# A change to a kernel

A Trainium2 kernel in raw Bass. Each change is traced through the code before it is run; then its result is given, and at the end why.

## The inputs

From the reference program:

~~~python
D_MODEL = 1024
BATCH = 1
SEQ = 1024
DEPTH = 2
GRID_W = 64
CTX_LEN = 256
HEAD_DIM = 64
NA_HEADS = 6
NA_WIN_ROWS = 8
NA_WIN_COLS = 16
GQA_HEADS = 6
GQA_KV_HEADS = 2
Q_BLOCK = 128
ROPE_THETA = 10000.0
HG_HEADS = 4
HG_CHUNK = 64
LB_FLOOR = 1e-30
WA = NA_HEADS * HEAD_DIM
WB = GQA_HEADS * HEAD_DIM
WKV = GQA_KV_HEADS * HEAD_DIM
WC = HG_HEADS * HEAD_DIM
MIX_WIDTH = WA + WB + WC
COL_LAYOUT = (('a_k', WA), ('a_v', WA), ('b_k', WKV), ('b_v', WKV), ('c_f', WC), ('c_b', WC), ('c_i', WC),
              ('a_q', WA), ('b_q', WB), ('c_q', WC), ('c_g', WC))
KEY_SIDE_COLS = 2 * WA + 2 * WKV + 3 * WC
IN_COLS = KEY_SIDE_COLS + WA + WB + 2 * WC
D_FF = 2816
CONV_W = 3
N_MOD = 6
DEEPNORM_ALPHA = (2.0 * DEPTH) ** 0.25
DEEPNORM_BETA = (8.0 * DEPTH) ** -0.25
LN_EPS = 1e-6
RMS_EPS = 1e-6
kernel_name = 'hybrid_natten_gqa_hgrn2_dit_block'
_drawn_inputs = setup_inputs
def setup_inputs(seed: int = 0) -> dict:
    key = jax.random.key(seed)
    ks = jax.random.split(key, 21)
    def nrm(k, shape, scale):
        return jax.random.normal(k, shape, jnp.float32) * scale
    D = D_MODEL
    return {
        'x': nrm(ks[0], (BATCH, SEQ, D), 1.0),
        'c': nrm(ks[1], (BATCH, D), 1.0),
        'ctx': nrm(ks[2], (BATCH, CTX_LEN, D), 1.0),
        'c_ctx': nrm(ks[3], (D,), 1.0),
        'w_ada': nrm(ks[4], (DEPTH, D, N_MOD * D), 0.5 * D ** -0.5),
        'b_ada': nrm(ks[5], (DEPTH, N_MOD * D), 0.02),
        'w_in': nrm(ks[6], (DEPTH, D, IN_COLS), D ** -0.5),
        'w_out': nrm(ks[7], (DEPTH, MIX_WIDTH, D), DEEPNORM_BETA * MIX_WIDTH ** -0.5),
        'na_rpb': nrm(ks[8], (DEPTH, NA_HEADS, 2 * NA_WIN_ROWS - 1, 2 * NA_WIN_COLS - 1), 0.1),
        'q_norm': 1.0 + nrm(ks[9], (DEPTH, HEAD_DIM), 0.02),
        'k_norm': 1.0 + nrm(ks[10], (DEPTH, HEAD_DIM), 0.02),
        'hg_lower_bound': 1.0 + nrm(ks[11], (DEPTH, 2, WC), 0.1),
        'hg_norm': 1.0 + nrm(ks[12], (DEPTH, HEAD_DIM), 0.02),
        'ln1_g': 1.0 + nrm(ks[13], (DEPTH, D), 0.02),
        'ln1_b': nrm(ks[14], (DEPTH, D), 0.02),
        'w_up': nrm(ks[15], (DEPTH, D, 2 * D_FF), D ** -0.5),
        'conv_w': nrm(ks[16], (DEPTH, CONV_W, 2 * D_FF), CONV_W ** -0.5),
        'conv_b': nrm(ks[17], (DEPTH, 2 * D_FF), 0.02),
        'w_down': nrm(ks[18], (DEPTH, D_FF, D), DEEPNORM_BETA * D_FF ** -0.5),
        'ln2_g': 1.0 + nrm(ks[19], (DEPTH, D), 0.02),
        'ln2_b': nrm(ks[20], (DEPTH, D), 0.02),
    }
def setup_inputs(seed=0):
    import zlib
    import numpy as np
    out = dict(_drawn_inputs(seed))
    spreads = {}
    factors = {'ctx': 6.899,
     'c_ctx': 3.063,
     'b_ada': 5.545,
     'na_rpb': 64.0,
     'q_norm': 23.527,
     'k_norm': 21.982,
     'hg_lower_bound': 8.0,
     'hg_norm': 51.434,
     'conv_b': 8.0}
    for name, (base, spread) in spreads.items():
        noise = np.random.default_rng([zlib.crc32(name.encode()), seed]).standard_normal(out[name].shape)
        drawn = base * np.exp(spread * noise) if base else spread * noise
        out[name] = jnp.asarray(drawn.astype(out[name].dtype))
    for name, factor in factors.items():
        out[name] = (out[name] * factor).astype(out[name].dtype)
    return out
~~~

## The kernel

This version passes the check below. Parts that the changes do not touch are left out, as marked.

~~~python
from contextlib import ExitStack
import concourse.bass as bass
from concourse import mybir
P = 128
D = 1024
KT = D // P
LAT, CTX = 1024, 256
T = LAT + CTX
NT, NTL = T // P, LAT // P
DEPTH = 2
GRID_W, ROWS = 64, LAT // 64
WIN_R, WIN_C = 8, 16
# ... lines 13 to 15 left out
FT = D_FF // P
NPAIR = FT // 2
N_MOD = 6
# ... lines 19 to 25 left out
GROUPS = [(0, 512), (512, 512), (1024, 256)]
# ... lines 27 to 31 left out
STRIP_W = 8
NEAR_W = 3 * STRIP_W
def strips(p):
    first, last = max(p - 1, 0), min(p + 1, NTL - 1)
# ... lines 36 to 53 left out
N_ROWS = 7 * DEPTH + 9
# ... lines 55 to 58 left out
def late_tiles(l):
    parts = [(l, 2 * D, N_MOD * D)] + [(l + 1, 0, 2 * D)] * (l < DEPTH - 1)
    return [(m, a) for m, first, end in parts for a in range(first, end, ADA_LATE_W)]
N_EARLY = (8, 0)
O_ORDER = [0, 1, 4, 5, 2, 3, 6, 7]
def n_late(l):
    return sum(len(late_tiles(m)) for m in range(l + 1))
def q_tiles(l):
    return NT if l < DEPTH - 1 else NTL
# ... lines 68 to 77 left out
def pieces(nq):
    return [(0, 512, 0), (512, 512, 0)] + [(1024, 256, 1)] * (nq == NT)
# ... lines 80 to 89 left out
    def on(self, instruction, by=1):
# ... lines 91 to 95 left out
def turn_blocks(unit):
    p = query_tile(unit)
    if unit[0] == "A":
        if p >= NTL:
            return [[0, 1]]
        return [[0, 1], [2, 3]] if strips(p)[1] == 2 else [[0, 1, 2], [3, 4]]
# ... lines 102 to 110 stand in the diff
            nq = q_tiles(l)
            for r in range(3):
                for name in "kvq":
                    self.gemm(("in", l, COL["a_" + name] + P * r), ("A", l, r, name))
# ... lines 115 to 117 left out
            for what, name in B_STEPS:
                if what == "gemm":
                    self.gemm(("in", l, B_PARTS[name]), ("B", l, name))
# ... lines 121 to 124 left out
            for name, col in C_PARTS:
                self.gemm(("in", l, col), ("C", l, name))
# ... lines 127 to 137 left out
            for m in range(KT):
                self.gemm(("out", l, m), ("W", l, m))
            self.broadcasts(2 * l, 2)
            for i in range(NPAIR + 1):
                if i < NPAIR:
                    for f in (2 * i, 2 * i + 1):
                        for half in range(2):
                            self.gemm(("up", l, f, half), ("F", l, f, half))
                if i:
                    for q in range(2):
                        self.gemm(("down", l, i - 1, q), *[("Y", l, i - 1, m) for m in range(4 * q, 4 * q + 4)])
            if l < DEPTH - 1:
# ... lines 150 to 159 left out
    def slot(self, *key):
        assert key not in self.use, key
        self.use[key] = len(self.use)
    def gemm(self, tile, *uses):
# ... lines 164 to 170 stand in the diff
        for i in range(NT):
            e["stat"].append(("h", 0, i))
            e["xh"].append(("h", 0, i))
        for l in range(DEPTH):
# ... lines 175 to 186 left out
        for st, (l, _) in enumerate(STAGES):
            e["corr"] += [(st, k, n) for k in range(KT) for n in range(len(pieces(q_tiles(l))))]
# ... lines 189 to 191 left out
def build(nc, x, c, ctx, c_ctx, w_ada, b_ada, w_in, w_out, na_rpb, q_norm, k_norm, hg_lower_bound, hg_norm,
          ln1_g, ln1_b, w_up, conv_w, conv_b, w_down, ln2_g, ln2_b,
          identity, reverse_columns, rotate_halves, swap_heads, head_means, level_masks, rope_cos, rope_sin, window_mask, out, dump=None):
    plan = Plan()
    events = plan.events()
# ... lines 197 to 200 left out
    with ExitStack() as stack:
# ... lines 202 to 204 left out
        psum = stack.enter_context(nc.psum_tensor("psum", [P, 8, 512], F32))
# ... lines 206 to 213 left out
        H, O, W = 0, 8 * KT * T, 12 * KT * T
        G = W + 6 * KT * P * 4
        C = G + 51200
        h_hi = place("h_hi", [KT, T], H, F32R)
        h_lo = place("h_lo", [KT, T], H + 4 * KT * T, F32R)
        o_chan = place("o_chan", [KT, T], O)
        y_chan = place("y_chan", [KT, T], O)
# ... lines 221 to 291 left out
        S = mod_rows
# ... lines 293 to 317 left out
        b_sin = g("b_sin", [LAT], 5 * T + LAT)
        b_tmp = [g(f"b_tmp{n}", [T], (5 + n) * T + 2 * LAT) for n in range(2)]
        b_vt = g("b_vt", [T], 7 * T + 2 * LAT)
# ... lines 321 to 356 left out
        def both_halves(acc, second, many, rows_=slice(0, P)):
            a = acc[rows_]
            return bass.AP(tensor=a.tensor, offset=a.offset, ap=[list(a.ap[0]), [second, 2], [1, many]])
        f_hi = g("f_hi", [2, 2, T], 0, F32R)
        f_lo = g("f_lo", [2, 2, T], 4 * T, F32R)
        f_t = g("f_t", [2, T], 8 * T)
        r_mid = nc.dram_tensor("r_mid", (KT, P, LAT), F32, kind="Internal").ap()
# ... lines 364 to 366 left out
        for name in (
            "const_landed", "rows_landed", "cond_zeroed", "cond_ready", "fold_ready", "mods_rows", "mods_full", "rows_turned", "vec_ready",
            "ada_landed0", "ada_landed1", "ada_landed2", "ada_landed3", "masks_landed", "ada_used", "mods_ready", "late_landed0", "late_landed1",
# ... lines 370 to 376 stand in the diff
            "ln_landed", "mean_ready", "rstd_ready", "xh_ready",
            "x1_ready", "x1_stored0", "x1_stored1",
            "bias_landed", "scores_full0", "scores_full1", "scores_taken0", "scores_taken1", "probs_ready0", "probs_ready1",
            "turn_full0", "turn_full1", "turn_taken0", "turn_taken1", "recip_ready", "shared_bank", "out_ready", "out_taken",
            "khi_ready", "klo_ready", "qhi_ready", "qlo_ready", "sq_ready", "act_headrstd", "headnorm_ready", "rope_ready", "rope_landed",
            "kn_ready", "x_ready", "ko_ready", "el_ready", "by_ready", "d_ready", "state_ready", "o_squared", "hg_rstd", "gated", "o_hi_ready", "h_split",
            "conv_start", "conv_done", "silu_done", "a_whole", "a_hi_ready", "a_ready",
            "pe_step", "act_step", "dve_step", "pool_step", "sp_done",
# ... lines 385 to 398 stand in the diff
            return psum[:].rearrange("p b n -> p (b n)")[:, first:first + T]
        def turn_full(*chunk):
            n = plan.turn[chunk]
            return s[f"turn_full{n % 2}"], n // 2 + 1
        def turn_taken(*chunk):
            n = plan.turn[chunk]
            return s[f"turn_taken{n % 2}"], n // 2 + 1
        def w_loads(tile):
# ... lines 407 to 412 stand in the diff
            n = nth("corr", *piece) - 1
            return s[f"corr_full{n % 2}"], n // 2 + 1
        def corr_taken(*piece):
# ... lines 416 to 425 left out
        def groups(l):
            return GROUPS if q_tiles(l) == NT else GROUPS[:2]
        phases = []
        for l in range(DEPTH):
# ... lines 430 to 448 left out
        def _(sp):
# ... lines 450 to 461 left out
            def load_weights(n):
                kind, l, a, *b = plan.tiles[n]
                dst = w_raw[:, n % 2].rearrange("p (k n) -> p k n", k=2 if kind == "down" else KT)
# ... lines 465 to 467 left out
                if kind == "out":
                    cols = w_out[l][:, P * a:P * a + P]
                    for rows_, at_, first, end in ((slice(0, P), 0, 0, 3), (slice(0, HD), 384, 3, 6),
                                                   (slice(HD, P), 576, 3, 6), (slice(0, P), 768, 6, 8)):
                        many = (rows_.stop - rows_.start) * (end - first)
                        sp.dma_start(dst[rows_, first:end, :],
                                     cols[at_:at_ + many].rearrange("(k p) n -> p k n", k=end - first)).then_inc(landed, 16)
# ... lines 475 to 511 left out
            for l in range(DEPTH):
                for r in range(3):
                    weights_up_to("in", l, COL["a_q"] + P * r)
                    sp.wait_ge(*phase_entered("A", l, r))
                    if r == 0:
                        for qr in range(ROWS):
                            row = ROWS - 1 - qr
                            at_ = 0 if row < ROWS // 2 else GRID_W // 2
# ... lines 520 to 522 left out
                        for qc in range(STRIP_W):
                            col = 2 * STRIP_W - 1 - qc
# ... lines 525 to 563 left out
                for m in range(KT):
                    if m >= 2:
                        weights_up_to("out", l, m)
                        sp.wait_ge(*freed("W", l, m - 2))
                    load_residual(l, m)
                weights_up_to("down", l, NPAIR - 1, 1)
                if l < DEPTH - 1:
                    weights_up_to("in", l + 1, COL["a_v"])
                    for m in range(KT):
                        sp.wait_ge(*freed("Y", l, NPAIR - 1, m))
                        sp.dma_start(r_mid[m], y_chan[:, m, 0:LAT]).then_inc(s["r_stored"], 16)
            sp.wait_ge(*phase_entered("post"))
            ln_in.on(sp.dma_start(n_g[:], spread(ln2_g[DEPTH - 1])), 16)
            ln_in.on(sp.dma_start(n_b[:], spread(ln2_b[DEPTH - 1])), 16)
# ... lines 578 to 583 left out
        def _(pool):
            def split_tile(n):
                pool.wait_ge(s[f"w_landed{n % 2}"], w_counts[n])
                if n >= 2:
                    pool.wait_ge(*full(*plan.tile_last[n - 2]))
# ... lines 589 to 598 left out
            for l in range(DEPTH):
                for n in range(done, plan.tile["in", l, C_PARTS[0][1]] + 1):
                    split_tile(n)
                done = plan.tile["in", l, C_PARTS[0][1]] + 1
                pool.wait_ge(s["khi_ready"], l + 1)
                pool.tensor_tensor(k_lo[:], b_k[:], k_hi[l][:].bitcast(F32), ALU.subtract).then_inc(s["klo_ready"], 1)
                for n in range(done, plan.tile["out", l, 0]):
                    split_tile(n)
                done = plan.tile["out", l, 0]
                decays_by_value(l)
                end = plan.tile["down", l, NPAIR - 1, 1] + 1
# ... lines 610 to 612 left out
        @block.tensor
        def _(pe):
            def wait(token):
# ... lines 616 to 622 stand in the diff
            bank_order = Signal(s["shared_bank"])
            def gemm_step(n, acc, k, parts):
                for j, (w, a) in enumerate(((w_hi, h_hi), (w_hi, h_lo), (w_lo, h_hi))):
                    weight = w[:, n % 2].rearrange("p (k n) -> p k n", k=KT)[:, k]
                    for t0, tn in parts:
                        last = pe.matmul(acc[:, t0:t0 + tn], weight, a[:, k, t0:t0 + tn],
                                         start=(k == 0 and j == 0), stop=(k == KT - 1 and j == 2))
                return last
            def correct(st, k, n):
                nq = q_tiles(STAGES[st][0])
                t0, tn, who = pieces(nq)[n]
# ... lines 634 to 637 left out
                pe.matmul(psum[:, corr_bank(st, k, n), 0:tn], wvec[rows_, who, k // 4, :], rank_rows[rows_, t0:t0 + tn],
                          start=True, stop=True).then_inc(corr_full(st, k, n)[0], 1)
            def normed_gemms(st, tiles, keys):
                nq = q_tiles(STAGES[st][0])
                many = len(pieces(nq))
                parts = GROUPS if nq == NT else GROUPS[:2]
                wait(freed("bc", st, 1))
                for n in range(many):
                    correct(st, 0, n)
                for k in range(-1, KT):
# ... lines 648 to 652 left out
                    for at_, (tile, key) in enumerate(zip(tiles, keys)):
                        if at_ == 1 and many == 3 and k < KT - 2:
# ... lines 655 to 657 left out
                        n = plan.tile[tile]
# ... lines 659 to 661 left out
                        last = gemm_step(n, slot(*key), k, parts)
                        if k == KT - 1:
                            fill(last, *key)
            def setup_rows(st, who):
                wait((s["set_built"], 2 * st + who + 1))
                for kk in range(2):
                    last = turn(psum[:, 6, P * kk:P * kk + P], S[:, P * kk:P * kk + P])
                if who == 0:
# ... lines 670 to 673 left out
            def statistics(st, m):
                wait((s["sq_ready2"], KT * st + m + 1))
                for kind in range(2):
                    src = sq[:, m % 2] if kind else y_chan[:, m]
# ... lines 678 to 683 left out
            def spread_columns(nq, tiles, of, *key):
# ... lines 685 to 687 left out
                fill(last, *key)
# ... lines 689 to 700 left out
            def spread_moments(l):
                nq = q_tiles(l)
                many = len(pieces(nq))
                done = len(pieces(NT)) * 2 * l
                for n in range(2):
                    for j, (t0, tn, _) in enumerate(pieces(nq)):
                        at_ = done + many * n + j
                        if many * n + j >= 2:
                            wait((s["x1b_taken"], at_ - 1))
                        for i in range(t0 // P, (t0 + tn) // P):
                            c_ = stat_place(nq, i)
# ... lines 712 to 722 stand in the diff
                    if k in between:
                        between[k]()
                    if ready:
                        wait(ready(k))
# ... lines 727 to 735 stand in the diff
                turn(psum[:, 6, 224 * l:224 * l + MODS], rows[0:MODS, 5 * l, :], MODS)
                for j in range(4):
# ... lines 738 to 742 left out
            turn(psum[:, 5, 0:2 * DEPTH * 2 * KT], rows[0:2 * DEPTH * 2 * KT, 14, :], 2 * DEPTH * 2 * KT)
            turn(psum[:, 6, 472:478], rows[0:3 * DEPTH, 13, :], 3 * DEPTH).then_inc(s["rows_turned"], 1)
            wait((s["cond_ready"], 1))
            def modulation(group, i, weight, first, last_tile):
                for k in range(KT // 2):
                    for part in range(4):
                        upper, half = divmod(part, 2)
                        last = pe.matmul(psum[32 * part:32 * part + 32, 7, P * group:P * group + P],
                                         cond[:, KT // 2 * upper + k, 30 - 2 * i:62 - 2 * i],
                                         weight(KT // 2 * upper + k)[:, P * half:P * half + P],
# ... lines 753 to 766 left out
            def turn_normed(key):
                wait((s["xh_ready"], nth("xh", *key)))
                wait(before(*key))
                acc = slot(*key)
                for k in range(KT):
                    last = turn(acc[:, P * k:P * k + P], n_xh[:, nth("xh", *key) % 2, P * k:P * k + P])
                return fill(last, *key)
# ... lines 774 to 779 left out
            def turn_probs(unit, head, c):
# ... lines 781 to 783 left out
                n = plan.turn[chunk]
# ... lines 785 to 834 left out
            def phase_a(l, r):
                first = 0
                if l == 0 and r == 0:
                    for k in range(KT):
                        wait((s["first_ready"], k + 1))
                        for name in "kv":
                            tile, key = ("in", l, COL["a_" + name]), ("A", l, r, name)
                            if k == 0:
                                wait((s["w_ready"], plan.tile[tile] + 1))
# ... lines 844 to 856 left out
                wait(freed("A", l, r, "v"))
# ... lines 858 to 862 left out
                def scores(unit):
                    p = unit[3]
                    if p == 0:
                        for name in ("q", "k", "vt"):
                            wait(freed("A", l, r, name))
# ... lines 868 to 870 left out
                    parts = [(0, LAT, CTX)]
# ... lines 872 to 884 left out
            def phase_b(l):
                for what, name in B_STEPS:
                    parts = groups(l) if name[0] == "q" else GROUPS
# ... lines 888 to 892 left out
                    weight = {"ms": means, "rot": rot, "turn": None}[what]
                    if what == "turn":
                        wait(freed("B", l, name))
# ... lines 896 to 898 left out
                    else:
                        wait((s["headnorm_ready"], nth("bn", l, name)))
                        parts = GROUPS[:2]
# ... lines 902 to 911 left out
                def scores(unit):
                    j, i = divmod(unit[2], q_tiles(l))
                    n = nth("split", *unit)
                    if unit[2] == 0:
                        wait((s["klo_ready"], l + 1))
                        wait(freed("B", l, "v", "turn"))
                        wait(freed("B", l, "q2", "rot"))
# ... lines 919 to 921 left out
                    parts = [[(0, 512), (512, 512), (1024, 256)], [(0, 256), (256, 512), (768, 512)]]
                    if i >= NTL:
                        parts = [[(1024, 256)], [(1024, 256)]]
# ... lines 925 to 945 left out
            def phase_c(l):
                nq = q_tiles(l)
                second = halves_at(l)
                def turn_part(name):
                    key = ("C", l, name, "t")
                    wait(freed("C", l, name))
# ... lines 952 to 957 left out
                def late(many):
                    for n in range(first_late + done_late[0], min(first_late + done_late[0] + many, n_late(l))):
                        home, landed, at_ = late_home(n)
                        wait((s[landed], at_))
# ... lines 962 to 987 left out
                def att(n, tile):
                    key = ("C", l, "att", n, tile)
                    if n == 0:
                        wait((s["kn_ready"], nth("kn", l, tile, 1)))
                        wait(freed("C", l, f"q{tile}"))
# ... lines 993 to 996 left out
                    acc = slot(*key)
# ... lines 998 to 1020 left out
                def added(k):
                    tile, way = WAYS[k]
                    key = ("C", l, "D", k)
                    wait(freed("C", l, "kd", k))
                    wait(before(*key))
                    acc = slot(*key)
# ... lines 1027 to 1036 left out
                def outputs(tile, amid={}):
                    key = ("C", l, "out", tile)
                    wait(freed("C", l, "att", len(STEPS), tile))
                    wait((s["state_ready"], 4 * l + 2 * tile + 2))
                    wait(before(*key))
                    acc = slot(*key)
                    def at_(head, c, b):
# ... lines 1044 to 1086 left out
                wait(freed("C", l, "i1", "t"))
# ... lines 1088 to 1100 left out
                outputs(1, amid={2: lambda: mean_squares(0),
                                 4: lambda: fold_modulations(l + 2, 2 if l < DEPTH - 1 else 1)})
                leave(pe, full("C", l, "out", 1), "C", l)
                return lambda: mean_squares(1)
            def phase_o(l, last_mean_squares):
# ... lines 1106 to 1110 left out
                def turn_x(m, n):
                    t0, tn, _ = pieces(nq)[n]
                    def run():
# ... lines 1114 to 1119 left out
                        wait((s["set_taken"], min(max(m - 1, 0), 2)))
                        for i in range(tn // P):
                            last = turn(psum[:, 6, P * i:P * i + P], o_x[:, m % 2, t0 // P + i, :])
                        last.then_inc(s["xt_full"], 1)
                    return run
                for m in range(KT):
                    turns = {k: turn_x(m, n) for n, k in enumerate((3, 6, 7) if m == 0 else (1, 3, 5))} if l == 0 else {}
                    gemm(("out", l, m), ("W", l, m), groups(l),
                         ready=(lambda k: (s["h_split"], nth("osplit", l, k))) if m == 0 else None,
                         between={**turns, **first_between} if m == 0 else turns, order=O_ORDER if m == 0 else None)
# ... lines 1130 to 1133 left out
                    if m == 2:
                        wait((s["set_taken"], 4 * l + 1))
# ... lines 1136 to 1140 left out
            def phase_f(l):
# ... lines 1142 to 1144 left out
                for i in range(NPAIR + 1):
                    if i < NPAIR:
                        for f in (2 * i, 2 * i + 1):
                            for half in range(2):
# ... lines 1149 to 1161 stand in the diff
                    statistics(2 * l + 1, KT - 1)
                    return s["stats_done"], KT * (2 * l + 2)
                return last
            def phase_post():
                for i in range(NTL):
                    key = ("y", i)
                    wait(before(*key))
                    for k in range(KT):
                        last = turn(slot(*key)[:, P * k:P * k + P], y_chan[:, k, P * i:P * i + P])
                    last = fill(last, *key)
                return last
            for l in range(DEPTH):
# ... lines 1174 to 1181 left out
        def _(dve):
            own = Signal(s["dve_step"])
            def step(ins):
                token = own.on(ins)
                dve.wait_ge(*token)
                return token
# ... lines 1188 to 1194 stand in the diff
            also(dve.memset(psum[:, 7, :], 0.0))
            say("cond_zeroed", dve.memset(cond[:], 0.0))
            also(dve.memset(zeros[:], 0.0))
            also(dve.memset(ones[:], 1.0))
            also(dve.memset(low_rows[:], 0.0))
            step(dve.memset(wst[:], 0.0))
            for j in (0, N_STAT + 4):
                also(dve.memset(wst[:, :, j:j + 1], 1.0 / D))
            also(dve.memset(c_el[:, :, :, 0:1], 0.0))
# ... lines 1204 to 1211 left out
            also(dve.tensor_scalar(head_g[:, 0, :], psum[:, 6, 472:474], -QSCALE, None, ALU.mult))
            also(dve.tensor_copy(head_g[:, 1:3, :], psum[:, 6, 474:478].rearrange("p (n l) -> p n l", l=DEPTH)))
            also(dve.tensor_copy(ln_ch[:].rearrange("p v g k -> p (v g k)"), psum[:, 5, 0:2 * DEPTH * 2 * KT]))
# ... lines 1215 to 1230 left out
            def take_modulation_rows(many):
                dve.wait_ge(*also(dve.tensor_copy(mod_rows[:, 0:P * many], psum[:, 7, 0:P * many])))
# ... lines 1233 to 1359 left out
            def take_setup(st, who):
                dve.wait_ge(s["set_full"], 2 * st + who + 1)
# ... lines 1362 to 1365 left out
                say("set_taken", dve.scalar_tensor_tensor(
                    out=table, in0=psum[:, 6, 0:2 * P], scalar=low_rows[:, 0:1], in1=table.bitcast(F32),
                    op0=ALU.mult, op1=ALU.add))
# ... lines 1369 to 1376 left out
            def norm_tail(st):
# ... lines 1378 to 1434 left out
                dve.wait_ge(*freed("bc", st, 0))
# ... lines 1436 to 1438 left out
                dve.wait_ge(*release(dve.scalar_tensor_tensor(
# ... lines 1440 to 1462 left out
            def phase_a(l, r):
# ... lines 1464 to 1470 left out
                if r == 0:
                    for p in (0, 1, NTL - 1):
                        at_ = bias_at(p)[0]
                        also(dve.memset(a_bias[:, :, at_:at_ + CTX], 0.0))
                dve.wait_ge(s["bias_landed"], 16 * n_bias_loads(l, r))
                for hh in range(2):
# ... lines 1477 to 1480 left out
                    for p in (0, 1, NTL - 1):
                        at_, first = bias_at(p)
# ... lines 1483 to 1491 left out
                def lowest(unit, hh, c_):
                    p = unit[3]
                    acc, to = scores_at(unit, hh), prob(unit, hh)
# ... lines 1495 to 1500 left out
                    at_ = bias_at(p)[0]
# ... lines 1502 to 1508 left out
            def phase_b(l):
                for k, name in enumerate(B_NORMED):
# ... lines 1511 to 1514 left out
                    dve.wait_ge(*freed("B", l, name))
# ... lines 1516 to 1524 left out
                    dve.wait_ge(*release(dve.tensor_tensor(src[:, 0:LAT], slot("B", l, name, "rot")[:, 0:LAT], b_sin[:],
# ... lines 1526 to 1528 left out
                def lowest(unit, hh, c_):
# ... lines 1530 to 1532 left out
                    acc = scores_at(unit, hh).rearrange("p (b n) -> p b n", n=P)[:, blocks, :]
# ... lines 1534 to 1546 left out
            def phase_c(l):
# ... lines 1548 to 1555 left out
                def first_queries(tile):
                    dve.wait_ge(*freed("C", l, f"q{tile}"))
                    dve.wait_ge(*freed("C", l, f"i{tile}", "t"))
# ... lines 1559 to 1565 left out
                def longer(n, tile):
                    h = STEPS[n - 1]
                    for way, first, then in ((0, KF, QF), (1, QB, KB)):
# ... lines 1569 to 1576 left out
                        also(ins) if way == 0 else say("x_ready", ins)
                def masked(n, tile):
                    key = ("C", l, "att", n, tile)
                    dve.wait_ge(*freed("C", l, "att", n - 1, tile))
                    src = both_halves(slot(*key), halves_at(l), CHUNK * nq).rearrange("p h (b t) -> p h b t", t=CHUNK)
                    mask = masks[:, n - 1, :].unsqueeze(1).unsqueeze(1).broadcast_to([P, 2, nq, CHUNK])
                    release(dve.copy_predicated(out=c_att[:, tile, :, 0:nq, :], mask=mask, data=src), *key)
# ... lines 1584 to 1601 left out
                also(dve.tensor_copy(c_el[:, :, 0, 1:4], end[:, :, 0, 2 * NTL + 1:NCH]))
                also(dve.tensor_copy(c_el[:, :, 0, 4:NCH], end[:, :, 0, 0:2 * NTL]))
                dve.wait_ge(*also(dve.tensor_copy(c_el[:, :, 1, 1:NCH], end[:, :, 1, NCH - 2::-1])))
# ... lines 1605 to 1612 left out
                take_modulation_rows(2 if l < DEPTH - 1 else 1)
                dve.wait_ge(s["mods_full"], l + 2)
                last = modulation(l, 2 * KT, MODS, 0)
                if l < DEPTH - 1:
                    last = modulation(l + 1, 0, 2 * KT, 1)
                leave(dve, last, "C", l)
            def gate(l, tile):
                w = P * q_tiles(l)
                dve.wait_ge(s["hg_rstd"], 2 * l + tile + 1)
                o = c_o[:, tile, 0, 0:w]
                step(dve.scalar_tensor_tensor(out=o, in0=o, scalar=head_g[:, 2, l:l + 1], in1=c_o[:, tile, 1, 0:w],
# ... lines 1624 to 1637 stand in the diff
                gate(l, 0)
                for k in O_ORDER:
                    if k == 3:
# ... lines 1641 to 1644 left out
                    say("h_split", dve.tensor_tensor(h_lo[:, k, 0:w], o_chan[:, k, 0:w], h_hi[:, k, 0:w].bitcast(F32),
# ... lines 1646 to 1651 left out
                if l:
                    residual_gains(2 * l - 1)
                    for n in range(2):
                        dve.wait_ge(*freed("old", l, n))
# ... lines 1656 to 1679 left out
            def phase_post():
                dve.wait_ge(s["ln_landed"], 32)
                for i in range(NTL + 1):
# ... lines 1683 to 1685 left out
                    if i:
# ... lines 1687 to 1692 left out
                        dve.wait_ge(*release(dve.scalar_tensor_tensor(out=x, in0=slot(*key)[:, 0:D], scalar=mean, in1=n_g[:],
# ... lines 1694 to 1699 left out
            def phase_f(l):
                ctx_too = q_tiles(l) == NT
# ... lines 1702 to 1704 left out
                moments_spread = len(pieces(NT)) * 2 * l + len(pieces(q_tiles(l))) * 2
                def residual(k):
                    w = P * q_tiles(l)
                    x = y_chan[:, k, 0:w]
                    dve.wait_ge(s["x1b_taken"], moments_spread)
                    step(dve.tensor_tensor(x, x, x1_b[0][:, 0:w], ALU.mult))
                    say("xn_ready", dve.tensor_tensor(x, x, x1_b[1][:, 0:w], ALU.subtract))
                def conv(f, half):
                    key = ("F", l, f, half)
                    w = f_t[:, half]
                    acc = slot(*key)
                    dve.wait_ge(s["conv_start"], nth("conv", l, f, half))
                    parts = [(0, LAT)] + [(LAT, T)] * ctx_too
                    for j in (0, 2):
                        at_col = 224 * l + MODS + 2 * FT * j + FT * half + f
                        for a, b in parts:
                            dst, src = (w[:, a + 1:b], acc[:, a:b - 1]) if j == 0 else (w[:, a:b - 1], acc[:, a + 1:b])
                            ins = dve.scalar_tensor_tensor(out=dst, in0=src, scalar=vec[:, at_col:at_col + 1], in1=dst,
                                                           op0=ALU.mult, op1=ALU.add)
                            if (j, b) == (2, parts[-1][1]):
                                dve.wait_ge(*release(ins, *key))
                            elif b == parts[-1][1]:
                                step(ins)
                            else:
                                also(ins)
                w = T if ctx_too else LAT
# ... lines 1731 to 1733 left out
                def low_half(f):
                    dve.wait_ge(s["a_hi_ready"], nth("ff", l, f))
                    hi, lo = f_hi[:, f // 2 % 2, f % 2, 0:w], f_lo[:, f // 2 % 2, f % 2, 0:w]
                    say("a_ready", dve.tensor_tensor(lo, f_t[:, 0, 0:w], hi.bitcast(F32), ALU.subtract))
                def add_up(i, m):
                    key = ("Y", l, i, m)
# ... lines 1740 to 1745 stand in the diff
                for i in range(NPAIR + 1):
                    if i < NPAIR:
                        f = 2 * i
                        last_setup = 2 * l + 1 if i == 4 and l < DEPTH - 1 else None
# ... lines 1750 to 1759 left out
                        if i >= 2:
                            dve.wait_ge(*full("Y", l, i - 2, KT - 1))
# ... lines 1762 to 1771 left out
                        if i == 3 and l < DEPTH - 1:
                            setup_sums(2 * l + 1)
                            setup_rows(2 * l + 1, 0)
# ... lines 1775 to 1781 stand in the diff
                return last
            for l in range(DEPTH):
# ... lines 1784 to 1791 left out
        def _(act):
            own = Signal(s["act_step"])
            def step(ins):
                token = own.on(ins)
# ... lines 1796 to 1802 stand in the diff
            def copy(dst, src, scale=1.0):
                return act.activation(dst, src, ACT.Copy, scale=scale)
            consts = Signal(s["const_landed"])
# ... lines 1806 to 1809 left out
            for l in range(DEPTH):
# ... lines 1811 to 1814 left out
            for v, vector in enumerate(vector[l] for l in range(DEPTH) for vector in (ln1_g, ln1_b, ln2_g, ln2_b)):
# ... lines 1816 to 1819 left out
            for n, gain in enumerate((q_norm, k_norm, hg_norm)):
                for half in range(2):
                    rows_in.on(act.dma_start(rows[DEPTH * n:DEPTH * (n + 1), 13, HD * half:HD * (half + 1)], gain), 16)
# ... lines 1823 to 1837 left out
            for i in range(NT + 2):
                if i < NT:
                    rstd_of(("h", 0, i))
                if i >= 2:
                    key = ("h", 0, i - 2)
                    act.wait_ge(*full(*key))
                    last = release(copy(xh_t[:, :, P * (i - 2):P * (i - 1)],
                                        slot(*key)[:, 0:D].rearrange("p (k t) -> p k t", t=P)), *key)
            end_phase(act, last, "h0")
            def first_tiles():
                act.wait_ge(s["mods_ready"], 1)
                for i in (NT - 2, NT - 1):
                    act.wait_ge(*freed("h", 0, i))
# ... lines 1851 to 1913 left out
            def squares(st, m, key):
                w = P * q_tiles(STAGES[st][0])
                act.wait_ge(*freed(*key))
# ... lines 1917 to 1919 left out
            def phase_a(l, r):
# ... lines 1921 to 1926 left out
                for name, dst in (("k", a_k), ("v", a_vt)):
                    act.wait_ge(*full("A", l, r, name))
                    acc = slot("A", l, r, name)
# ... lines 1930 to 1945 left out
            def phase_b(l):
# ... lines 1947 to 1950 left out
                def take(name):
# ... lines 1952 to 1955 left out
                    if name != "v":
                        act.wait_ge(*freed(*key))
# ... lines 1958 to 1963 left out
                def head_rstd(name):
# ... lines 1965 to 1968 left out
                    act.wait_ge(*release(act.activation(tmp[:, 0:w], slot(*key)[:, 0:w], ACT.Ln, bias=EPS), *key))
# ... lines 1970 to 1998 left out
            def phase_c(l):
# ... lines 2000 to 2003 left out
                for name, _ in C_PARTS:
                    j = int(name[1])
                    key = ("C", l, name)
                    acc = slot(*key)
                    act.wait_ge(*full(*key))
                    if name[0] in "fb":
                        way = "fb".index(name[0])
                        k_ = c_x[:, j, (KF, KB)[way]]
                        act.wait_ge(*release(act.activation(k_, acc[:, 0:T], ACT.Sigmoid, scale=-1.0), *key))
# ... lines 2013 to 2047 left out
                for tile in range(2):
                    key = ("C", l, "att", len(STEPS), tile)
                    act.wait_ge(*full(*key))
                    act.wait_ge(*freed("C", l, "att", len(STEPS) - 1, tile))
# ... lines 2052 to 2057 left out
                def take_added(k):
# ... lines 2059 to 2066 left out
                    act.sem_inc(s[f"freed{plan.use[key] % 2}"], 1)
# ... lines 2068 to 2076 left out
            def end_of_recurrence(l):
                nq = q_tiles(l)
                w = P * nq
                def take_outputs(tile):
# ... lines 2081 to 2088 left out
                    act.wait_ge(*freed(*key))
                    act.sem_inc(s["o_squared"], 1)
                def head_rstd(tile):
                    key = ("C", l, "ms", tile)
                    act.wait_ge(*full(*key))
                    act.wait_ge(*release(act.activation(c_o[:, tile, 1, 0:w], slot(*key)[:, 0:w], ACT.Ln, bias=EPS), *key))
# ... lines 2095 to 2118 left out
            def phase_o(l):
# ... lines 2120 to 2122 left out
                def residual(m):
                    if l == 0:
                        for n, (t0, tn, _) in enumerate(pieces(nq)):
                            act.wait_ge(s["xt_full"], 3 * m + n + 1)
                            if n == 0 and m >= 2:
                                act.wait_ge(*freed("W", l, m - 2))
# ... lines 2129 to 2144 left out
            def phase_f(l):
# ... lines 2146 to 2158 left out
                for f in range(FT):
                    for half in range(2):
# ... lines 2161 to 2167 left out
                        if half == 0:
# ... lines 2169 to 2172 left out
                            act.wait_ge(*freed(*key))
# ... lines 2174 to 2177 left out
                    if f >= 4 and f % 2 == 0:
                        act.wait_ge(*full("Y", l, f // 2 - 2, KT - 1))
# ... lines 2180 to 2213 left out
    axis, half, freq = lane % HD // 32, lane % 32 // 16, lane % 16
# ... lines 2215 to 2236 left out
~~~

## The check

Each version is built for the chip and then run in the instruction-level simulator with its race detector on. The run must end, and the outputs must be finite and agree with the reference within bounds. A version can fail by a data race, a semaphore race, a deadlock, NaN or inf, wrong values, a read of memory that it has not written, or a refusal by the build. The simulator fills memory that was never written with NaN and refuses most reads of bytes that still belong to an earlier tile.

## Change 1, to the kernel above

~~~diff
--- before.py
+++ after.py
@@ -102,9 +102,12 @@
     return [[0, 1, 2, 3], [4, 5, 6, 7], [8, 9]] if p < NTL else [[8, 9]]
 def turned_by_dve(unit, head, c):
     return c == 2 if unit[0] == "B" else (head, c) == (1, 1)
+def in_third(*key):
+    return key[0] == "Y" and key[3] == 1 and key[2] != NPAIR - 1 and (key[1], key[2]) != (0, 3)
 class Plan:
     def __init__(self):
         self.use, self.tile, self.tiles, self.tile_last, self.turn = {}, {}, [], [], {}
+        self.third = {}
         for i in range(NT):
             self.slot("h", 0, i)
         for l in range(DEPTH):
@@ -164,7 +167,10 @@
         self.tile[tile] = len(self.tiles)
         self.tiles.append(tile)
         for key in uses:
-            self.slot(*key)
+            if in_third(*key):
+                self.third[key] = len(self.third)
+            else:
+                self.slot(*key)
         self.tile_last.append(uses[-1])
     def events(self):
         e = {k: [] for k in ("stat", "xh", "unit", "bn", "kn", "xr", "xo", "osplit", "conv", "ff", "corr", "split")}
@@ -370,7 +376,7 @@
             "late_landed2", "early_landed", "late_used", "lb_shifted", "lb_exps", "lb_ready",
             "phase_end",
             "w_landed0", "w_landed1", "w_hi_done", "w_ready",
-            "full0", "full1", "freed0", "freed1",
+            "full0", "full1", "freed0", "freed1", "full_third", "freed_third",
             "res_landed0", "res_landed1", "r_stored", "set_built", "set_full", "set_taken", "xt_full", "xt_taken",
             "xn_ready", "res_ready", "sq_ready2", "stats_done", "sraw_ready", "scol_full", "var_ready", "act_rstd", "gain_col",
             "cols_ready", "rank_hi", "x1b_full", "x1b_taken", "corr_full0", "corr_full1", "corr_taken0", "corr_taken1", "hk_hi", "hk_ready", "first_landed0", "first_landed1", "first_landed2", "first_landed3", "first_landed4", "first_landed5", "first_landed6", "first_landed7", "first_landed8", "first_landed9", "first_hi", "first_ready",
@@ -385,14 +391,26 @@
         ):
             s[name] = sem(name)
         def full(*key):
+            if key in plan.third:
+                return s["full_third"], plan.third[key] + 1
             n = plan.use[key]
             return s[f"full{n % 2}"], n // 2 + 1
         def freed(*key):
+            if key in plan.third:
+                return s["freed_third"], plan.third[key] + 1
             n = plan.use[key]
             return s[f"freed{n % 2}"], n // 2 + 1
         def slot(*key):
             n = plan.use[key] % 2
             return psum[:, 3 * n:3 * n + 3, :].rearrange("p b n -> p (b n)")
+        def columns(key, a, b):
+            if key not in plan.third:
+                return slot(*key)[:, a:b]
+            if a >= LAT:
+                return slot(*key[:3], 0)[:, T - LAT + a:T - LAT + b]
+            return psum[:, 6:8, :].rearrange("p b n -> p (b n)")[:, a:b]
+        def shared(l, pair):
+            return ("Y", l, pair, 1) in plan.third and q_tiles(l) == NT
         BANK, OUT_BANK = (5, 6), 7
         def scores_at(unit, head):
             first = head * (1024 if unit[0] == "A" else T)
@@ -407,6 +425,8 @@
             return 4 if tile[0] == "out" else 2 if tile[0] == "in" and tile[2] in ("q0", "q1", "q2") else 1
         w_counts = [16 * sum(w_loads(t) for t in plan.tiles[n % 2:n + 1:2]) for n in range(len(plan.tiles))]
         def before(*key):
+            if key in plan.third:
+                return s["freed_third"], plan.third[key]
             n = plan.use[key]
             return (s[f"freed{n % 2}"], n // 2) if n >= 2 else None
         def corr_full(*piece):
@@ -616,7 +636,7 @@
                 if token is not None and token[1] > 0:
                     pe.wait_ge(*token)
             def fill(ins, *key):
-                ins.then_inc(s[f"full{plan.use[key] % 2}"], 1)
+                ins.then_inc(full(*key)[0], 1)
                 return full(*key)
             def turn(out_ap, in_ap, rows_=P):
                 return pe.transpose(out_ap, in_ap, ident[0:rows_, 0:rows_])
@@ -712,11 +732,10 @@
                             last = turn(psum[:, 6 + (many * n + j) % 2, P * i - t0:P * i - t0 + P],
                                         token[:, n, c_:c_ + 1].broadcast_to([P, P]))
                         last.then_inc(s["x1b_full"], 1)
-            def gemm(tile, key, parts, kt=KT, col=0, x_hi=h_hi, x_lo=h_lo, ready=None, between={}, order=None):
+            def gemm(tile, key, parts, kt=KT, col=0, x_hi=h_hi, x_lo=h_lo, ready=None, between={}, order=None, fills=True):
                 n = plan.tile[tile]
                 wait((s["w_ready"], n + 1))
                 wait(before(*key))
-                acc = slot(*key)
                 halves = ((w_hi, x_hi), (w_hi, x_lo), (w_lo, x_hi))
                 order = order or range(kt)
                 for k in order:
@@ -727,9 +746,9 @@
                     for j, (w, a) in enumerate(halves):
                         weight = w[:, n % 2].rearrange("p (k n) -> p k n", k=kt)[:, k, col:col + P]
                         for t0, tn in parts:
-                            last = pe.matmul(acc[:, t0:t0 + tn], weight, a[:, k, t0:t0 + tn],
+                            last = pe.matmul(columns(key, t0, t0 + tn), weight, a[:, k, t0:t0 + tn],
                                              start=(k == order[0] and j == 0), stop=(k == order[-1] and j == 2))
-                return fill(last, *key)
+                return fill(last, *(key if fills is True else fills)) if fills else None
             wait((s["const_landed"], 16 * N_CONSTS))
             wait((s["rows_landed"], 16 * N_ROWS))
             for l in range(DEPTH):
@@ -1149,13 +1168,30 @@
                                 if f:
                                     gemm(("up", l, f, half), ("F", l, f, half), groups(l))
                                 if f == 8 and l < DEPTH - 1:
+                                    if half == 0:
+                                        wait(freed("Y", l, 2, 1))
                                     setup_rows(2 * l + 1, half)
                     if i:
                         wait((s["a_ready"], nth("ff", l, 2 * i - 1)))
                         for q in range(2):
                             for m in range(4 * q, 4 * q + 4):
-                                last = gemm(("down", l, i - 1, q), ("Y", l, i - 1, m), groups(l), kt=2,
-                                            col=P * (m % 4), x_hi=f_hi[:, (i - 1) % 2], x_lo=f_lo[:, (i - 1) % 2])
+                                if (i, m) == (1, 1):
+                                    wait((s["x1b_taken"], len(pieces(NT)) * 2 * l + 2 * len(pieces(q_tiles(l)))))
+                                if (i, m) == (5, 1) and l < DEPTH - 1:
+                                    wait((s["set_taken"], 2 * (2 * l + 1) + 2))
+                                if (i, m) == (NPAIR, 1) and l < DEPTH - 1:
+                                    wait(freed("Y", l, NPAIR - 2, 1))
+                                def down(parts, **more):
+                                    return gemm(("down", l, i - 1, q), ("Y", l, i - 1, m), parts, kt=2, col=P * (m % 4),
+                                                x_hi=f_hi[:, (i - 1) % 2], x_lo=f_lo[:, (i - 1) % 2], **more)
+                                if m < 2 and shared(l, i - 1):
+                                    if m == 0:
+                                        down(groups(l), fills=False)
+                                    else:
+                                        down(groups(l)[2:], fills=("Y", l, i - 1, 0))
+                                        last = down(groups(l)[:2])
+                                else:
+                                    last = down(groups(l))
                                 if i == NPAIR and m and l < DEPTH - 1:
                                     statistics(2 * l + 1, m - 1)
                 if l < DEPTH - 1:
@@ -1188,7 +1224,7 @@
             def also(ins):
                 return own.on(ins)
             def release(ins, *key):
-                ins.then_inc(s[f"freed{plan.use[key] % 2}"], 1)
+                ins.then_inc(freed(*key)[0], 1)
                 return freed(*key)
             def say(name, ins):
                 ins.then_inc(s[name], 1)
@@ -1624,14 +1660,20 @@
                                               op0=ALU.mult, op1=ALU.mult))
                 say("gated", dve.tensor_tensor(o_chan[:, 6 + tile, 0:w], o, o_chan[:, 6 + tile, 0:w], ALU.mult))
             def gated_residual(key, m, l, mod, base):
+                first_two = key[0] == "Y" and m < 2 and shared(l, key[2])
                 ctx_too = q_tiles(l) == NT
                 for a, b, who in [(0, LAT, 0)] + [(LAT, T, 1)] * ctx_too:
-                    ins = dve.scalar_tensor_tensor(out=y_chan[:, m, a:b], in0=slot(*key)[:, a:b],
+                    ins = dve.scalar_tensor_tensor(out=y_chan[:, m, a:b], in0=columns(key, a, b),
                                                    scalar=mods[:, l, KT * mod + m, who:who + 1], in1=base[:, a:b],
                                                    op0=ALU.mult, op1=ALU.add)
-                    if who == ctx_too:
+                    if first_two and (m, who) == (1, 0):
+                        release(ins, *key)
+                    elif first_two and (m, who) == (1, 1):
+                        return release(ins, *key[:3], 0)
+                    elif who == ctx_too and not first_two:
                         return release(ins, *key)
-                    also(ins)
+                    else:
+                        also(ins)
             def phase_o(l):
                 nq = q_tiles(l)
                 w = P * nq
@@ -1740,6 +1782,8 @@
                     dve.wait_ge(*full(*key))
                     if i:
                         dve.wait_ge(*freed("Y", l, i - 1, m))
+                        if m == 1 and shared(l, i - 1):
+                            dve.wait_ge(*freed("Y", l, i - 1, 0))
                     else:
                         dve.wait_ge(s["res_ready"], KT * 2 * l + m + 1)
                     return gated_residual(key, m, l, 5, y_chan[:, m])
@@ -1775,7 +1819,7 @@
                     for m in range(KT):
                         if i:
                             last = add_up(i - 1, m)
-                        if m == 0 and i < NPAIR:
+                        if m == (1 if i else 0) and i < NPAIR:
                             low_half(f + 1)
                     if i == NPAIR - 1 and l < DEPTH - 1:
                         before_tail(2 * l + 1)
@@ -1796,7 +1840,7 @@
                 act.wait_ge(*token)
                 return token
             def release(ins, *key):
-                ins.then_inc(s[f"freed{plan.use[key] % 2}"], 1)
+                ins.then_inc(freed(*key)[0], 1)
                 return freed(*key)
             def say(name, ins):
                 ins.then_inc(s[name], 1)
~~~

### Trace

1. The hunks in order.
 - `in_third` and `self.third`: Y keys with m=1 leave the two-slot numbering, except pair 10 and (l=0, pair 3).
 - `Plan.gemm`: routes keys to `third` or `slot`.
 - Two new semaphores, `full_third` and `freed_third`.
 - `full`, `freed`, `before` get a third branch; `columns` and `shared` are new.
 - `fill` and both `release` helpers take the semaphore from `full()`/`freed()`.
 - PE `gemm`: writes through `columns`, gains `fills`.
 - PE `phase_f`: waits before `setup_rows`, and at (1,1), (5,1), (11,1); a split m=0/m=1 order.
 - `gated_residual`: reads through `columns`, with new releases.
 - `add_up`: one extra wait.
 - `low_half(f+1)` moves from after m=0 to after m=1 when i>0.

2. Sizes. FT=22 and NPAIR=11, T=1280, LAT=1024. Slot 0 is banks 0-2, slot 1 banks 3-5, 1536 columns each, of which a tile uses 1280. `columns(key,0,512)` is bank 6, `columns(key,512,1024)` bank 7. For the context, a=1024 and b=1280 give `slot(Y0)[:, 1280:1536]`, the upper 256 columns of the slot's third bank. Every matmul output stays in one bank and is at most 512 columns. All in bounds, and all written by TensorE and read by VectorE, which is legal.

3. Does the shared bank break accumulation? Y0's context is in columns 1024..1279 of the slot and Y1's in 1280..1535, one bank. The Trainium skill's PSUM page says a starting matmul clears the written bits of the whole bank, not the data. `down(groups(l), fills=False)` finishes k=0,1 and all three j for Y0 before `down(groups(l)[2:], ...)` starts. Y0 adds nothing afterwards, so its data survive. Only one group is open at a time.

4. Does VectorE read that bank while TensorE writes Y1's context into it? Y0's `full` is no longer attached to Y0's last matmul. `fills=("Y", l, i - 1, 0)` puts it on the last matmul of Y1's context. The same page states that matmuls complete in program order, so at that increment both parts have landed. After it TensorE writes Y1 latents in banks 6,7, then Y m=2 in the other slot. VectorE's `add_up(...,0)` reads only Y0's slot. No collision.

5. Releases, for a shared pair. m=0: `first_two` is true, neither special branch matches, both instructions go to `also`, and the function returns None; `last` is overwritten by m=7. m=1: who=0 matches `(1, 0)` and increments `freed_third`; who=1 matches `(1, 1)` and increments Y0's freed. So Y0's slot is freed once, after both its own reads and Y1's context read. For l=1, `shared` is false, and `who == ctx_too` (0==0) releases the third key alone. For pair 3 and pair 10, the plain path runs. Each key gets exactly one increment.

6. Counts. In l=0 third indices are pairs 0,1,2→0,1,2, pair 4→3, ..., pair 9→8; l=1 starts at 9, pair 9 is 18. `before` waits index, `full` waits index+1; only TensorE fills and only VectorE frees. For pair 4, `before` asks 3, supplied by pair 2. Each context-part call also waits `before` of the third, harmless. The slot numbering drops one use per third key, and every printed use of it goes through `plan.use`, `slot`, `full`, `freed` or `before`. `plan.tile_last` holds m=3 or m=7, never a third key.

7. Does the changed parity harm a fixed-bank user? `halves_at(l)` is not printed. It is used as `both_halves(slot(*key), halves_at(l), CHUNK * nq)`, a step inside one accumulator where the width depends on l through nq; this gives no sign of depending on slot parity. Its definition is left out, and the verdict cannot rest on it.

8. Next-pair reads of `y_chan`. `add_up(i,0)` waits `freed(Y,i-1,0)`, now raised by the later context instruction of m=1, behind m=0's writes on the same queue. The old code likewise covered the latent write by the context instruction's increment. `add_up(i,1)` waits the third's freed for latents, and `if m == 1 and shared(l, i - 1)` adds Y0's freed for the context write. At pair 4, `shared(0,3)` is false and pair 3's own release covers it. SP and ACT wait on pair 10 only, whose keys are ordinary.

9. Who else writes banks 6,7 inside `phase_f`? The printed loop has `setup_rows` at f=8 and `statistics` at i=11, plus the moments spread before.
 - Moments: `(i, m) == (1, 1)` waits x1b_taken at 6 for l=0, 6+4=10 for l=1, equal to `moments_spread`. The correction banks feed the normalised operand that f=0's gemm consumes earlier; the exact waits are left out.
 - Setup: before f=8 `wait(freed("Y", l, 2, 1))` drains pair 2; pair 3 avoids the banks; pair 4 at i=5 waits set_taken 2*(1)+2=4, matching `2 * st + who + 1` for st=1, who=1.
 - Statistics first run after m=1 at i=11, where `freed("Y", l, NPAIR - 2, 1)` was awaited. For l=1 no statistics follow.

10. Do these waits close a cycle? x1b_taken: VectorE's `residual` needs the same count before any `add_up(0,·)`, so the takes cannot await those adds. An ACT take placed behind F of f=4 would need PE past this wait; those lines are left out, though nothing printed puts it there. Freed(Y,0,2,1) comes in VectorE's i=3 pass, whose inputs PE issued at i=3. Set_taken 4 comes from the setup pass tied to `i == 4` on VectorE, before PE's i=5 down. 

11. `low_half(f+1)` after m=1. At i=1 the low half of f=3 follows `add_up(0,1)`, which needs pair 0's down, which needs a_ready for f=1, issued at VectorE i=0 with m==0. At i=10 f=21 follows `add_up(9,1)`. PE's m=3 needs Y0 freed, also raised by that add. No loop: m=0 and m=1 depend on nothing after them. m=2 waits the other slot's earlier F tile, freed by a conv ahead of the adds.

12. Weighing. The riskiest new access is TensorE writing Y1's context in the bank that holds Y0; it is closed by moving Y0's full behind that write and Y0's freed behind the last read. Bank 6/7 reuse is closed by the four added waits. Remaining doubt sits in left-out lines: readers of banks 6,7 around the setup and moments. The forecast is that the version ends with correct values.

Verdict before the run: it passes the check (chance of passing: 79 in 100).

### Result

The version passed the check. It also gave the right result on a Trainium2 chip.

## Why change 1 passed

A near version failed with a data race:

~~~text
PsumBankConflict: PSUM bank conflict (core 0): DVE READ(psum) and the earlier PE WRITE(psum) both use PSUM bank 2, partitions 0-31, and nothing orders them: the earlier instruction is PE instruction #7091 and engine DVE is only synchronized with PE instructions through #7073.
Prior Instruction I-10427 :  PE Matmult out=[dt.float32@psum_set+1280:[[4096, 128], [1, 256]]] in=[dt.float32r@f_hi_163_set+2304:[[5120, 128], [1, 256]], dt.float32r@w_split_54_set+2688:[[6144, 128], [1, 128]]] start_tensor_calc=False stop_tensor_calc=True tile_size=(128, 128) tile_position=(0, 0)  update:S[full_third]++1
[cut]
~~~

From that version to this one (the hunks that bear on the fault; one other is left out):

~~~diff
--- before.py
+++ after.py
@@ -407,6 +407,9 @@
             if key not in plan.third:
                 return slot(*key)[:, a:b]
-            at_ = 6 * 512 if b <= LAT else T - LAT
-            return psum[:].rearrange("p b n -> p (b n)")[:, at_ + a:at_ + b]
+            if a >= LAT:
+                return slot(*key[:3], 0)[:, T - LAT + a:T - LAT + b]
+            return psum[:, 6:8, :].rearrange("p b n -> p (b n)")[:, a:b]
+        def shared(l, pair):
+            return ("Y", l, pair, 1) in plan.third and q_tiles(l) == NT
         BANK, OUT_BANK = (5, 6), 7
         def scores_at(unit, head):
@@ -730,5 +733,5 @@
                                         token[:, n, c_:c_ + 1].broadcast_to([P, P]))
                         last.then_inc(s["x1b_full"], 1)
-            def gemm(tile, key, parts, kt=KT, col=0, x_hi=h_hi, x_lo=h_lo, ready=None, between={}, order=None):
+            def gemm(tile, key, parts, kt=KT, col=0, x_hi=h_hi, x_lo=h_lo, ready=None, between={}, order=None, fills=True):
                 n = plan.tile[tile]
                 wait((s["w_ready"], n + 1))
@@ -746,5 +749,5 @@
                             last = pe.matmul(columns(key, t0, t0 + tn), weight, a[:, k, t0:t0 + tn],
                                              start=(k == order[0] and j == 0), stop=(k == order[-1] and j == 2))
-                return fill(last, *key)
+                return fill(last, *(key if fills is True else fills)) if fills else None
             wait((s["const_landed"], 16 * N_CONSTS))
             wait((s["rows_landed"], 16 * N_ROWS))
@@ -1179,6 +1182,15 @@
                                 if (i, m) == (NPAIR, 1) and l < DEPTH - 1:
                                     wait(freed("Y", l, NPAIR - 2, 1))
-                                last = gemm(("down", l, i - 1, q), ("Y", l, i - 1, m), groups(l), kt=2,
-                                            col=P * (m % 4), x_hi=f_hi[:, (i - 1) % 2], x_lo=f_lo[:, (i - 1) % 2])
+                                def down(parts, **more):
+                                    return gemm(("down", l, i - 1, q), ("Y", l, i - 1, m), parts, kt=2, col=P * (m % 4),
+                                                x_hi=f_hi[:, (i - 1) % 2], x_lo=f_lo[:, (i - 1) % 2], **more)
+                                if m < 2 and shared(l, i - 1):
+                                    if m == 0:
+                                        down(groups(l), fills=False)
+                                    else:
+                                        down(groups(l)[2:], fills=("Y", l, i - 1, 0))
+                                        last = down(groups(l)[:2])
+                                else:
+                                    last = down(groups(l))
                                 if i == NPAIR and m and l < DEPTH - 1:
                                     statistics(2 * l + 1, m - 1)
@@ -1649,4 +1661,5 @@
                 say("gated", dve.tensor_tensor(o_chan[:, 6 + tile, 0:w], o, o_chan[:, 6 + tile, 0:w], ALU.mult))
             def gated_residual(key, m, l, mod, base):
+                first_two = key[0] == "Y" and m < 2 and shared(l, key[2])
                 ctx_too = q_tiles(l) == NT
                 for a, b, who in [(0, LAT, 0)] + [(LAT, T, 1)] * ctx_too:
@@ -1654,7 +1667,12 @@
                                                    scalar=mods[:, l, KT * mod + m, who:who + 1], in1=base[:, a:b],
                                                    op0=ALU.mult, op1=ALU.add)
-                    if who == ctx_too:
+                    if first_two and (m, who) == (1, 0):
+                        release(ins, *key)
+                    elif first_two and (m, who) == (1, 1):
+                        return release(ins, *key[:3], 0)
+                    elif who == ctx_too and not first_two:
                         return release(ins, *key)
-                    also(ins)
+                    else:
+                        also(ins)
             def phase_o(l):
                 nq = q_tiles(l)
@@ -1765,4 +1783,6 @@
                     if i:
                         dve.wait_ge(*freed("Y", l, i - 1, m))
+                        if m == 1 and shared(l, i - 1):
+                            dve.wait_ge(*freed("Y", l, i - 1, 0))
                     else:
                         dve.wait_ge(s["res_ready"], KT * 2 * l + m + 1)
~~~

The weakest place is the bank that Y m=0 and m=1 share. In the passing version Y1's context goes to `slot(*key[:3], 0)[:, T - LAT + a:T - LAT + b]`, beside Y0's context in Y0's own slot. `down(groups(l)[2:], fills=("Y", l, i - 1, 0))` attaches Y0's full to the last matmul of Y1's context. VectorE's first read of the bank therefore follows both writes, since matmuls complete in program order. Y0's slot is freed only by `return release(ins, *key[:3], 0)`, after the last read.

The near version put that context at column `T - LAT + a`, which is 1280, always in bank 2, and filled Y0 at the end of its own gemm. The message shows PE #7091 writing column 1280 with `full_third`, while VectorE had seen PE only through #7073. The gap of 18 is one whole gemm of 2 k, 3 products and 3 parts. The reader was likely the add of Y0's context; the message does not name the DVE instruction.

The rule, in the Trainium skill's PSUM page and in the message, goes by bank and quadrant: disjoint columns do not separate two engines. The skill says the chip raises `PSUM_COLLISION`; the near version on a chip is not run.

The trace in hindsight. The forecast was right. Step 4 decided it, by following the moved full past Y1's context write; step 5 closed the release side. Step 8 is false in "SP and ACT wait on pair 10 only": ACT also has `act.wait_ge(*full("Y", l, f // 2 - 2, KT - 1))` for even f from 4 to 20, thus pairs 0 to 8. Those keys have m=7 and stay ordinary, so the conclusion stands. Steps 7, 9 and 10 leaned on left-out lines for `halves_at`, the correction waits and the takes on ACT. The pass settles those doubts for this check.

To carry over. When a PSUM tile is moved into the unused columns of another tile's bank, check that the first tile's full comes after the second tile's writes to that bank, or that those writes wait for the first tile's reads, and that the next write to the bank waits for every read there.
